# A change to a kernel

A Trainium2 kernel in raw Bass. Each change is traced through the code before it is run; then its result is given, and at the end why.

## The inputs

From the reference program:

~~~python
D_MODEL = 1024
BATCH = 1
SEQ = 256
DEPTH = 1
GRID_W = 64
SSM_HEADS = 16
SSM_HEAD_DIM = 64
SSM_INNER = SSM_HEADS * SSM_HEAD_DIM
SSM_GROUPS = 2
SSM_STATE = 128
SSM_CONV = 5
SSM_CHUNK = 128
CONV_CH = SSM_INNER + 2 * SSM_GROUPS * SSM_STATE
ATTN_HEADS = 8
ATTN_KV_HEADS = 2
ATTN_HEAD_DIM = 128
ATTN_Q_WIDTH = ATTN_HEADS * ATTN_HEAD_DIM
ATTN_KV_WIDTH = ATTN_KV_HEADS * ATTN_HEAD_DIM
ATTN_Q_BLOCK = 128
ROPE_THETA = 10000.0
ROPE_AXIS_DIM = ATTN_HEAD_DIM // 2
N_BRANCHES = 2
Z_END = SSM_INNER
XBC_END = Z_END + CONV_CH
DTF_END = XBC_END + SSM_HEADS
DTB_END = DTF_END + SSM_HEADS
Q_END = DTB_END + ATTN_Q_WIDTH
K_END = Q_END + ATTN_KV_WIDTH
V_END = K_END + ATTN_KV_WIDTH
IN_COLS = V_END + N_BRANCHES * D_MODEL
SPLITS = [Z_END, XBC_END, DTF_END, DTB_END, Q_END, K_END, V_END]
N_EXPERTS = 32
TOP_K = 4
D_EXPERT = D_MODEL
SWIGLU_LIMIT = 7.0
SWIGLU_ALPHA = 1.702
MOE_BLOCK = 128
NORM_EPS = 1e-6
kernel_name = "hybrid_ssd_axial_gqa_moe_encoder"
~~~

The reference program's inputs, by name, type and shape:

~~~text
x: float32 [1, 256, 1024]
g_mix: float32 [1, 1024]
w_in: float32 [1, 1024, 6176]
conv_w: float32 [1, 5, 1536]
conv_b: float32 [1, 1536]
dt_bias_f: float32 [1, 16]
dt_bias_b: float32 [1, 16]
a_log_f: float32 [1, 16]
a_log_b: float32 [1, 16]
d_skip: float32 [1, 16]
g_ssm: float32 [1, 1024]
q_norm_g: float32 [1, 128]
k_norm_g: float32 [1, 128]
w_br_ssm: float32 [1, 1024, 1024]
w_br_attn: float32 [1, 1024, 1024]
w_out: float32 [1, 1024, 1024]
g_ffn: float32 [1, 1024]
w_router: float32 [1, 1024, 32]
b_router: float32 [1, 32]
w_mlp1: float32 [1, 32, 1024, 2048]
b_mlp1: float32 [1, 32, 2048]
w_mlp2: float32 [1, 32, 1024, 1024]
b_mlp2: float32 [1, 32, 1024]
g_final: float32 [1024]
~~~

## The kernel

This version passes the check below. Parts that the changes do not touch are left out, as marked.

~~~python
import math
import concourse.bass as bass
from concourse import mybir
from contextlib import ExitStack
F32 = mybir.dt.float32
I32 = mybir.dt.int32
ALU = mybir.AluOpType
ACT = mybir.ActivationFunctionType
AXX = mybir.AxisListType.X
P = 128
D = 1024
SEQ = 256
TT = SEQ // P
KD = D // P
# ... lines 15 to 19 left out
XBC_TILES = (D + 2 * 2 * NST) // P
# ... lines 21 to 23 left out
XBC0 = D
# ... lines 25 to 27 left out
NE = 32
TOPK = 4
DE = D
LIMIT = 7.0
WARM = 4
ALPHA = 1.702
EPS = 1e-6
CAP = 64
NPASS = SEQ // CAP
# ... lines 37 to 40 left out
UNIT = KD * UW
RING_MIX = 10
SUMS = 4
RING = 16
PAIRS = RING // 2
# ... lines 46 to 52 stand in the diff
U_XBC, U_Z, U_K, U_Q, U_V, U_G, U_BA, U_BS, U_O = 0, 6, 10, 11, 15, 16, 24, 28, 32
N_MIX = 36
R_GMIX, R_GSSM, R_GFFN, R_CB, R_CW = 0, 8, 16, 24, 36
N_ROWS = R_CW + CONV * XBC_TILES
C_ID, C_ONE, C_LE = (P * i for i in range(3))
C_FIRST = 2 * P
C_IOTA = 3 * P
C_GE, C_NEGF, C_ZERO, C_NEGB = (C_IOTA + CAP + P * i for i in range(4))
# ... lines 61 to 64 left out
def shape_constants():
# ... lines 66 to 74 left out
    c[:, C_IOTA:C_IOTA + CAP] = np.arange(1, CAP + 1)[None, :]
# ... lines 76 to 87 left out
def encoder_layer(nc, x, g_mix, w_in, conv_w, conv_b, dt_bias_f, dt_bias_b, a_log_f, a_log_b, d_skip,
                  g_ssm, q_norm_g, k_norm_g, w_br_ssm, w_br_attn, w_out, g_ffn, w_router, b_router,
                  w_mlp1, b_mlp1, w_mlp2, b_mlp2, g_final, consts, out):
    with ExitStack() as ctx:
# ... lines 92 to 103 left out
        def sem(name):
            return ctx.enter_context(nc.semaphore(name))
        bank = [ctx.enter_context(nc.psum_tensor(f"bank{i}", [P, 512], F32)) for i in range(8)]
        ring = sb("ring", [P, RING, UNIT])
# ... lines 108 to 133 left out
        mix_only = sb("mix_only", [P, UNIT], at=place_of["cst"] + 4 * C_GE)
# ... lines 135 to 143 left out
        arena = sb("arena", [P, 10000])
# ... lines 145 to 157 left out
        slotW = arena[:, 0:512].rearrange("p (b t s) -> p b t s", b=2, t=TT)
        x32 = arena[:, 512:1024].rearrange("p (k s) -> p k s", k=KD)
        ga = arena[:, 1024:1536]
        ub = arena[:, 1536:2048]
        act32 = ub.rearrange("p (k s) -> p k s", k=KD)
        wT = arena[0:NE, 9536:9792]
        gfin = arena[:, 2048:3072]
        b2s = arena[0:NE, 2048:3072]
        grow = arena[NE:NE + 1, 2048:3072]
        sg = arena[:, 3072:3584]
        wide = arena[:, 3584:5632]
# ... lines 169 to 174 stand in the diff
                18: hT[:, :, :].rearrange("p k l -> p (k l)"), 19: xres[:, :, :].rearrange("p t d -> p (t d)")}
        lg36 = arena[:, 6912:6984].rearrange("p (t e) -> p t e", t=TT)
        lgt = lg36[:, :, 0:NE]
        left36 = arena[:, 6984:7056].rearrange("p (t e) -> p t e", t=TT)
        top8 = arena[:, 7056:7072].rearrange("p (t e) -> p t e", t=TT)
# ... lines 180 to 182 left out
        slot0 = slotW[:, 1, :, 0:CAP]
        m_leb = sb("m_leb", [P, P], BF16, at=place_of["arena"] + 4 * 9360)
        onesb = sb("onesb", [P, P], BF16, at=place_of["arena"] + 4 * 9424)
        msk = sb("msk", [P, TT, NE], BF16, at=place_of["arena"] + 4 * 9488)
        ssq = sb("ssq", [P, TT, 4], at=place_of["arena"] + 4 * 9520)
        hb1 = sb("hb1", [P, TT, D], BF16, at=place_of["arena"] + 4 * 7184)
        hb2 = sb("hb2", [P, TT, D], BF16, at=place_of["arena"] + 4 * (7184 + 1024))
        hb = (hb1, hb2, hb3)
        slotP = sb("slotP", [P, 2, TT, CAP], BF16, at=place_of["arena"] + 4 * (7184 + 2048))
# ... lines 192 to 195 left out
        ident = cst[:, C_ID:C_ID + P]
# ... lines 197 to 199 left out
        iota = cst[:, C_IOTA:C_IOTA + CAP]
        slot_full = [sem(f"slot_full{i}") for i in range(RING_MIX)]
        pair_full = [sem(f"pair_full{i}") for i in range(PAIRS)]
        half_full = [sem(f"half_full{h}") for h in range(2)]
# ... lines 204 to 235 left out
        w_ready = sem("w_ready"); wT_psum = sem("wT_psum"); wT_ready = sem("wT_ready")
        route_ready = sem("route_ready")
        p_ready = sem("p_ready"); x_psum = sem("x_psum"); x32_ready = sem("x32_ready")
        left_done = sem("left_done"); right_done = sem("right_done")
        left_h = sem("left_h"); right_h = sem("right_h")
        ga_ready = sem("ga_ready"); sg_ready = sem("sg_ready"); actT_ready = sem("actT_ready")
        hs_ready = sem("hs_ready"); t_psum = sem("t_psum")
        pw_psum = sem("pw_psum"); pw_ready = sem("pw_ready")
        hb_ready = sem("hb_ready"); res_ready = sem("res_ready"); ys_ready = sem("ys_ready"); c_psum = sem("c_psum")
        over_full = sem("over_full"); over_place = sem("over_place"); over_x = sem("over_x"); over_xr = sem("over_xr")
        over_h = sem("over_h"); over_ga = sem("over_ga"); over_sg = sem("over_sg"); over_act = sem("over_act")
        over_y = sem("over_y"); over_ys = sem("over_ys"); over_c = sem("over_c")
        over_wT = sem("over_wT"); over_step = sem("over_step"); over_left = sem("over_left")
        fsq_ready = sem("fsq_ready"); fr_ready = sem("fr_ready"); fin_ready = [sem(f"fin_ready{q}") for q in range(4)]
        def mix_slot(n):
            return n % RING_MIX
        def turn(g, first):
            return g - 2 if g >= PAIRS or not first else g
        def pair_at(g, first=False):
            return PAIR_ORDER[turn(g, first) % PAIRS]
        def unit_at(u, first=False):
            if first and u in AWAY:
                return AWAY[u]
            return ring[:, 2 * pair_at(u // 2, first) + u % 2, :]
        def mix_full(eng, n):
            eng.wait_ge(slot_full[mix_slot(n)], 16 * (n // RING_MIX + 1))
        def moe_full(eng, i, u):
            g = u // 2
            eng.wait_ge(pair_full[pair_at(g)], 16 * (turn(g, False) // PAIRS + 1) + i * (16 * BODY * EXP_PAIRS // PAIRS))
        def first_full(eng, u):
# ... lines 266 to 268 left out
            elif g in HALVED and u % 2 == 1:
                eng.wait_ge(half_full[HALVED.index(g)], 16)
            else:
                eng.wait_ge(pair_full[pair_at(g, True)], 16 * (turn(g, True) // PAIRS + 1))
        def unit_used(eng, i, u):
            eng.wait_ge(left_done, i * (BODY * EXP_UNITS) + (u + 1))
            eng.wait_ge(right_done, i * (BODY * EXP_UNITS) + (u + 1))
# ... lines 276 to 293 left out
                return cols(w_br_ssm[0], (n - U_BS) * UW)
            return cols(w_out[0], (n - U_O) * UW)
        w1v = w_mlp1[0].rearrange("e (a p j) n -> e a p (j n)", p=P, j=2)
        w2v = w_mlp2[0].rearrange("e (a p j) n -> e a p (j n)", p=P, j=4)
        def pair_src(e, r):
# ... lines 299 to 304 stand in the diff
            return w_mlp2[0].rearrange("e (a p h j) n -> e a h p (j n)", p=P, h=2, j=2)[e, r - KD // 2, h]
        def pair_dst(p):
            return ring[:, 2 * p:2 * p + 2, :].rearrange("p s n -> p (s n)")
        def k_view(s):
            return ring[:, s, :].rearrange("p (k n) -> p k n", k=KD)
# ... lines 310 to 328 left out
        def _(sp):
            def load_moe(i, g):
                p = pair_at(g)
                sp.dma_start(pair_dst(p), pair_src(i * BODY + g // EXP_PAIRS, g % EXP_PAIRS)).then_inc(pair_full[p], 16)
# ... lines 333 to 354 left out
            def load_first(g):
                p = pair_at(g, True)
                sp.dma_start(pair_dst(p), pair_src(g // EXP_PAIRS, g % EXP_PAIRS)).then_inc(pair_full[p], 16)
            def load_away(u):
                g = u // 2
                sp.dma_start(AWAY[u], half_src(g // EXP_PAIRS, g % EXP_PAIRS, u % 2)).then_inc(away_full, 16)
            sp.wait_ge(y_psum, KD)
            load_away(16)
            for g in range(PAIRS):
                first_free(pair_at(g, True))
# ... lines 365 to 369 left out
            for g in HALVED:
                p = pair_at(g, True)
                for h, done in ((0, pair_full[p]), (1, half_full[HALVED.index(g)])):
                    unit_used(sp, 0, 2 * (turn(g, True) - PAIRS) + h)
                    sp.dma_start(ring[:, 2 * p + h, :], half_src(g // EXP_PAIRS, g % EXP_PAIRS, h)).then_inc(done, 16)
            for g in range(HALVED[-1] + 1, BODY * EXP_PAIRS):
                t = turn(g, True) - PAIRS
                unit_used(sp, 0, 2 * (t + (2 if t >= PAIRS else 0)) + 1)
                load_first(g)
                if t == KD // 2 - 1:
                    sp.wait_ge(rows_done, 1)
                    sp.wait_ge(hb_ready, 1)
                    sp.wait_ge(res_ready, 1)
                    sp.wait_ge(away_full, 16 * 3)
                    load_away(19)
            with sp.Fori(1, NE // BODY - 1) as i:
                for g in range(BODY * EXP_PAIRS):
                    unit_used(sp, i, 2 * (g - PAIRS) + 1)
# ... lines 388 to 400 stand in the diff
                with sp.Fori(0, NE) as e:
                    for r in range(NPASS - 1):
                        sp.wait_ge(over_left, e * (NPASS - 1) + (r + 1))
                        sp.wait_ge(over_y, e * (NPASS - 1) + (r + 1))
                        for q in range(KD // 2):
                            sp.dma_start(pair_dst(q), pair_src(e, q)).then_inc(over_full, 16)
                        sp.wait_ge(over_h, e * (NPASS - 1) + (r + 1))
                        for q in range(2):
                            sp.dma_start(pair_dst(q), pair_src(e, KD // 2 + q)).then_inc(over_full, 16)
# ... lines 410 to 415 left out
        def _(pe):
# ... lines 417 to 420 left out
            for t in range(TT):
                pe.wait_ge(x_in[t], 16)
                for k in range(KD):
                    last = nc.tensor.transpose(bank[2 + k // 2][:, (k % 2) * 256 + t * P:(k % 2) * 256 + (t + 1) * P],
                                               xres[:, t, k * P:(k + 1) * P], ident)
# ... lines 426 to 429 left out
            nc.tensor.transpose(bank[6][:, 0:N_ROWS], prm[0:N_ROWS, :], ident[0:N_ROWS, 0:N_ROWS])
            for j in range(2):
                nc.tensor.transpose(bank[6][:, R_GFFN:R_GFFN + KD].rearrange("p (a j) -> p j a", j=2)[:, j, :], gfr[:, j, :], ident[0:4, 0:4])
            nc.tensor.transpose(bank[6][:, N_ROWS:N_ROWS + 8], dske[:, :], ident[0:8, 0:8]).then_inc(prm_ready, 1)
            pe.wait_ge(xr_ready, 1)
            for t in range(TT):
                last = nc.tensor.matmul(bank[7][:, t * P:(t + 1) * P], stat[:, t:t + 1].to_broadcast([P, P]), ident, start=True, stop=True)
# ... lines 437 to 639 left out
            def rows_in_sums(q, h):
                o = slice(h * 256, (h + 1) * 256)
                return nc.tensor.matmul(bank[SUMS + q][:, o], ident, fin(xres, q)[:, o], start=(h == 0), stop=False, skip_group_check=True)
# ... lines 643 to 654 left out
            def first_gather(k0, k1, b):
                for k in range(k0, k1):
                    for t in range(TT):
                        last = nc.tensor.matmul(bank[b][:, (k - k0) * CAP:(k - k0 + 1) * CAP], xres[:, t, (k // 2) * UW + k % 2:(k // 2 + 1) * UW:2],
                                                slot0[:, t, :], start=(t == 0), stop=(t == TT - 1))
                return last
            def gather(par, b):
                for k in range(KD):
                    for t in range(TT):
                        for part in (2, 1, 0):
                            last = nc.tensor.matmul(bank[b][:, k * CAP:(k + 1) * CAP], hb[part][:, t, k * P:(k + 1) * P],
# ... lines 666 to 674 stand in the diff
                return nc.tensor.matmul(bank[SUMS + q][:, :], wT_[rows, (q // 2) * P:(q // 2 + 1) * P],
                                        ysb[rows, :], start=False, stop=stop, skip_group_check=True)
# ... lines 677 to 692 stand in the diff
                w = unit_at(u, body0)
# ... lines 694 to 724 stand in the diff
                    last = nc.tensor.transpose(bank[3][0:NE, t * P:(t + 1) * P], wtok[:, t, 0:NE], ident)
                last.then_inc(wT_psum, 1)
            def bias_products(t):
                pe.wait_ge(wT_ready, 1)
                for hf in range(2):
# ... lines 730 to 735 left out
            def first_expert():
                pe.wait_ge(pw_ready, 1)
                for q in range(KD):
                    if q in (0, 2):
                        pe.wait_ge(x0_ready, 1 + q // 2)
                    if q == 2:
# ... lines 742 to 748 stand in the diff
                pe.wait_ge(hs_ready, 2)
                transposes(1).then_inc(t_psum, 1)
                pe.wait_ge(route_ready, 1)
                rows_in_sums(3, 0)
                rows_in_sums(3, 1).then_inc(rows_done, 1)
                pe.wait_ge(hb_ready, 3)
# ... lines 755 to 776 stand in the diff
                    if bias_too and q in (3, 5):
# ... lines 778 to 785 stand in the diff
                pe.wait_ge(ys_ready, e)
                for q in range(4):
# ... lines 788 to 797 stand in the diff
            first_expert()
            for c in range(1, BODY):
                expert(0, c, body0=True)
# ... lines 801 to 810 stand in the diff
            again = pe.value_load(over_i[0:1, 0:1], min_val=0, max_val=1)
            with pe.If(again > 0):
                nc.tensor.transpose(bank[3][:, 0:P], ident, ident).then_inc(over_left, 1)
                nc.tensor.transpose(bank[3][:, 0:P], ident, ident).then_inc(over_y, 1)
                with pe.Fori(0, NE) as e:
                    for r in range(NPASS - 1):
                        n = e * (NPASS - 1) + (r + 1)
                        pe.wait_ge(over_place, n)
                        gather(0, 3)
                        slot_transposes(0, 2).then_inc(over_x, 1)
                        pe.wait_ge(over_xr, n)
                        pe.wait_ge(over_full, n * (16 * EXP_PAIRS) - 16 * 2)
                        for k in range(KD):
                            cols_k = ring[:, k, :].rearrange("p (b a c i) -> p b a i c", b=2, a=2, i=4)
                            for m in range(16):
                                o = (m % KD) * CAP
                                last = nc.tensor.matmul(bank[m // 8][:, o:o + CAP],
                                                        cols_k[:, m // KD, m % 2, (m % KD) // 2, :], x32[:, k, :],
# ... lines 829 to 833 left out
                        pe.wait_ge(over_full, n * (16 * EXP_PAIRS))
                        for side in range(2):
                            for k in range(KD):
                                a, i = k // 4, k % 4
                                o = (i % 2) * D + side * 512
                                last = half_product(2, side, act32[:, 2 * i + a, :], ring[:, 2 * a + i // 2, o:o + 512],
                                                    k == 0, k == KD - 1)
                            if side == 0:
# ... lines 842 to 844 left out
                        for q in range(4):
                            last = combine(q, stop=True)
                        last.then_inc(over_c, 1)
        @block.scalar
        def _(act):
# ... lines 850 to 860 left out
            for b in range(2):
                act.wait_ge(xT_psum, 3 + b)
                nc.scalar.activation(hT[:, 4 + 2 * b:6 + 2 * b, :], bank[4 + b][:, :].rearrange("p (k l) -> p k l", k=2),
                                     ACT.Copy).then_inc(xT_high, 1)
            act.wait_ge(prm_ready, 1)
            nc.scalar.activation(prmT[:, :], bank[6][:, 0:N_ROWS + 8], ACT.Copy).then_inc(prm_taken, 1)
            act.dma_start(b1raw, b_mlp1[0]).then_inc(b1_in, 16)
            act.dma_start(wdt[:, :, :], w_in[0].rearrange("(k p) n -> p k n", p=P)[:, :, DT0:DT0 + 2 * NH]).then_inc(wdt_in, 16)
            at = 0
            for v in (dt_bias_f, dt_bias_b, a_log_f, a_log_b, b_router, k_norm_g, q_norm_g):
                act.dma_start(vec[:, at:at + v.shape[1]], v[0].partition_broadcast(P)).then_inc(vec_in, 16)
# ... lines 872 to 875 left out
            def b1_copy():
                act.wait_ge(prm_ready, 2)
                nc.scalar.activation(b1T[:, :, :], bank[7][:, :].rearrange("p (m e) -> p e m", m=16), ACT.Copy).then_inc(prm_taken, 1)
# ... lines 879 to 881 left out
            for u in range(6):
# ... lines 883 to 887 left out
                nc.scalar.activation(xp[:, u % 2, :, PAD:PAD + SEQ], bank[(U_XBC + u) % 2][:, :].rearrange("p (m l) -> p m l", m=2),
                                     ACT.Copy).then_inc(unit_taken, 1)
# ... lines 890 to 898 left out
            for b in range(4):
                act.wait_ge(xN_psum, b + 1)
                t = b // 2
                nc.scalar.activation(hN[:, t, (b % 2) * 512:(b % 2 + 1) * 512], bank[2 + b][:, :], ACT.Copy).then_inc(xN_ready, 1)
            for g in range(2):
                act.wait_ge(cb_psum, g + 1)
                nc.scalar.activation(cb[:, g, :, :], bank[6 + g][:, :].rearrange("p (i l) -> p i l", i=TT), ACT.Copy).then_inc(cb_ready, 1)
            act.wait_ge(dt_in, 1)
            act.wait_ge(vec_in, 16 * 7)
            nc.scalar.activation(dtu[:, :, :], dta[:, :, :], ACT.Exp, scale=-1.0).then_inc(dt_exp, 1)
            nc.scalar.activation(alog_b, alog_b, ACT.Exp).then_inc(dt_exp, 1)
            def qk_square(v, n):
                act.wait_ge(unit_done, n + 1)
                nc.scalar.activation(qk[:, :, v * 256:(v + 1) * 256], bank[n % 2][:, :].rearrange("p (t c) -> p t c", t=TT),
                                     ACT.Copy).then_inc(unit_taken, 1)
                act.wait_ge(unit_taken, n + 1)
                nc.scalar.activation(roped[:, :, v * 256:(v + 1) * 256], qk[:, :, v * 256:(v + 1) * 256], ACT.Square).then_inc(qsq_ready, 1)
            def qT_copy(v):
                act.wait_ge(qT_psum, v + 1)
                dst = kT if v == 0 else qT[:, 2 * v - 2:2 * v, :]
                nc.scalar.activation(dst, bank[2 + v % 4][:, :].rearrange("p (h l) -> p h l", h=2), ACT.Copy).then_inc(qT_ready, 1)
# ... lines 920 to 922 left out
            nc.scalar.activation(acsT[:, :], bank[7][0:96, 256:512], ACT.Copy).then_inc(acsT_ready, 1)
# ... lines 924 to 928 left out
            nc.scalar.activation(vN[:, :, :], bank[U_V % 2][:, :].rearrange("p (t c) -> p t c", t=TT), ACT.Copy).then_inc(unit_taken, 1)
# ... lines 930 to 945 left out
            for g in range(8):
                act.wait_ge(unit_done, U_G + g + 1)
                nc.scalar.activation(sig[:, 2 * g:2 * g + 2, :], bank[(U_G + g) % 2][:, :].rearrange("p (m l) -> p m l", m=2),
                                     ACT.Tanh, scale=0.5).then_inc(unit_taken, 1)
# ... lines 950 to 952 left out
                nc.scalar.activation(probT[:, :, :], bank[5][:, :].rearrange("p (i q) -> p i q", i=TT), ACT.Copy).then_inc(probT_ready, 1)
# ... lines 954 to 957 left out
                nc.scalar.activation(qT[:, g, :], bank[6][:, 0:256], ACT.Copy).then_inc(o_ready, 1)
# ... lines 959 to 962 left out
                nc.scalar.activation(xbcT[:, g, :], xbcT[:, g, :], ACT.Copy, scale=prmT[:, R_GSSM + g:R_GSSM + g + 1]).then_inc(yg_ready, 1)
            act.wait_ge(ssq_psum, 1)
            nc.scalar.activation(stat[:, 34:36], bank[7][:, 256:288].rearrange("p (t a) -> p a t", t=TT)[:, 0, :],
                                 ACT.Copy, bias=EPS, scale=1.0 / D).then_inc(ssq_ready, 1)
            act.wait_ge(rB_psum, 1)
            nc.scalar.activation(rB, bank[7][:, 256:512], ACT.Copy).then_inc(rB_ready, 1)
# ... lines 969 to 974 left out
            nc.scalar.activation(x1T[:, KD - 1, :], bank[0][:, 0:256], ACT.Copy,
                                 scale=prmT[:, R_GFFN + KD - 1:R_GFFN + KD]).then_inc(x1T_last, 1)
            act.wait_ge(x1r_ready, 1)
            for t in range(TT):
                last = nc.scalar.activation(in_row_order(hb1[:, t, :]), by_row_pairs(xres[:, t, :]), ACT.Copy, scale=stat[:, 20 + t:21 + t])
            last.then_inc(hb_ready, 1)
# ... lines 981 to 984 left out
            act.wait_ge(res_ready, 1)
            nc.scalar.activation(hb2[:, :, :], wide, ACT.Copy).then_inc(hb_ready, 1)
            act.wait_ge(res_ready, 2)
            nc.scalar.activation(hb3[:, :, :], wide, ACT.Copy).then_inc(hb_ready, 1)
            act.wait_ge(hb_ready, 3)
# ... lines 990 to 996 stand in the diff
                    nc.scalar.activation(wT[:, :], bank[3][0:NE, 0:SEQ], ACT.Copy).then_inc(wT_ready, 1)
# ... lines 998 to 1026 stand in the diff
                with act.Fori(0, NE) as e:
                    for r in range(NPASS - 1):
                        n = e * (NPASS - 1) + (r + 1)
                        act.wait_ge(over_x, n)
                        nc.scalar.activation(slotWT, bank[2][:, 0:256], ACT.Copy).then_inc(over_wT, 1)
                        act.wait_ge(over_ga, n)
                        nc.scalar.activation(sg, ga, ACT.Sigmoid, scale=ALPHA).then_inc(over_sg, 1)
                        act.wait_ge(over_left, n + 1)
                        act.wait_ge(over_y, n + 1)
                        nc.scalar.activation(ysb, bank[2][:, :], ACT.Copy).then_inc(over_ys, 1)
                        act.wait_ge(over_c, n)
            for q in range(4):
                act.wait_ge(c_psum, q + 1)
                nc.scalar.activation(wide[:, q * 512:(q + 1) * 512], bank[SUMS + q][:, :], ACT.Square, accum_out=stat[:, 28 + q:29 + q]).then_inc(fsq_ready, 1)
            for t in range(TT):
# ... lines 1042 to 1044 left out
                nc.scalar.activation(fin(hN, q), fin(hN, q), ACT.Copy, scale=stat[:, 36 + t:37 + t]).then_inc(fin_ready[q], 1)
        @block.gpsimd
        def _(pool):
# ... lines 1048 to 1053 left out
            def rsqrt_mean(o, n, count):
                link(nc.gpsimd.tensor_scalar(stat[:, o:o + n], stat[:, o:o + n], 1.0 / count, EPS, ALU.mult, ALU.add))
                return nc.gpsimd.tensor_tensor(stat[:, o:o + n], stat[:, o:o + n], stat[:, 40:40 + n], ALU.pow)
            pool.wait_ge(xsq_ready, 2)
            rsqrt_mean(0, TT, D).then_inc(xr_ready, 1)
# ... lines 1059 to 1061 left out
            for g in range(8):
                pool.wait_ge(ysq_ready, g + 1)
                nc.gpsimd.tensor_tensor(sqacc, sqacc, sqb, ALU.add).then_inc(ysq_added, 1)
# ... lines 1065 to 1068 left out
            rsqrt_mean(20, TT, D).then_inc(x1r_ready, 1)
# ... lines 1070 to 1075 left out
        def _(dve):
# ... lines 1077 to 1080 left out
            V.tensor_copy(dske[:, :].rearrange("j (h p) -> j h p", h=2),
                          dskr[:, :].unsqueeze(2).to_broadcast([8, 2, HD])).then_inc(dsk_ready, 1)
# ... lines 1083 to 1095 left out
            V.tensor_tensor(sel[:, :], sel[:, :], cst[0:96, C_ID + 64:C_ID + 96], ALU.add).then_inc(sel_ready, 1)
# ... lines 1097 to 1128 left out
            def rope(v):
# ... lines 1130 to 1134 left out
                V.tensor_reduce(ss, new, AXX, ALU.add).then_inc(qr_ready, 1)
# ... lines 1136 to 1149 left out
                V.tensor_tensor(new, new, tmp, ALU.add).then_inc(roped_ready, 1)
# ... lines 1151 to 1162 left out
            def seg_mask(g):
                for hh in range(2):
# ... lines 1165 to 1172 left out
                    V.scalar_tensor_tensor(e[:, 512:768], b[:, 256:512], b1, cst[:, C_ZERO:C_ZERO + 256], ALU.add, ALU.add).then_inc(seg_masked, 1)
# ... lines 1174 to 1204 left out
            for g in range(8):
# ... lines 1206 to 1209 left out
                V.scalar_tensor_tensor(xbcT[:, g, :], xbcT[:, g, :], prmT[:, N_ROWS + g:N_ROWS + g + 1], bank[7][:, 0:256],
                                       ALU.mult, ALU.add).then_inc(yz_ready, 1)
# ... lines 1212 to 1217 left out
            for u in range(4):
                n = U_BA + u
                dve.wait_ge(unit_done, n + 1)
                V.scalar_tensor_tensor(hT[:, 2 * u:2 * u + 2, :], sig[:, KD + 2 * u:KD + 2 * u + 2, :], 1.0,
                                       bank[n % 2][:, :].rearrange("p (m l) -> p m l", m=2), ALU.add, ALU.mult).then_inc(unit_taken, 1)
# ... lines 1223 to 1229 left out
            for u in range(4):
# ... lines 1231 to 1236 left out
                V.tensor_tensor(hT[:, 2 * u:2 * u + 2, :], hT[:, 2 * u:2 * u + 2, :], s, ALU.add).then_inc(mix_ready, 1)
# ... lines 1238 to 1243 left out
            V.memset(slotWT, 0.0).then_inc(pw_ready, 1)
# ... lines 1245 to 1247 left out
            for u in range(4):
# ... lines 1249 to 1251 left out
                V.scalar_tensor_tensor(x_, bank[n % 2][:, :].rearrange("p (t c) -> p t c", t=TT), 0.5, x_,
                                       ALU.mult, ALU.add).then_inc(unit_taken, 1)
# ... lines 1254 to 1256 left out
            V.tensor_reduce(stat[:, 20:22], ssq[:, :, :], AXX, ALU.add).then_inc(x1sum_ready, 1)
# ... lines 1258 to 1280 left out
            last.then_inc(p_ready, 1)
# ... lines 1282 to 1291 left out
            def first_residual(t):
                dve.wait_ge(hb_ready, 1)
# ... lines 1294 to 1302 left out
            first_residual(1).then_inc(res_ready, 1)
            dve.wait_ge(x_psum, 1)
            first_tokens(4, KD, 3).then_inc(x32_ready, 1)
            link(V.tensor_reduce(cnt[:, 0:1], bank[7][:, 2 * NE:3 * NE], AXX, ALU.max))
            link(V.tensor_scalar(cnt[:, 1:2], cnt[:, 0:1], float(CAP), None, ALU.is_gt))
            V.tensor_copy(over_i[:, :], cnt[:, 1:2]).then_inc(route_ready, 1)
            dve.wait_ge(w_ready, 1)
            for t in range(TT):
                for hf in range(2):
                    V.tensor_scalar(slotW[:, 0, t, hf * CAP:(hf + 1) * CAP], iota, rankm[:, t, 0:1], wtok[:, t, 0:1],
                                    ALU.is_equal, ALU.mult)
            dve.wait_ge(hb_ready, 2)
            dve.wait_ge(res_ready, 1)
            V.tensor_tensor(hs3, hs3, hb2[:, :, :], ALU.subtract).then_inc(res_ready, 1)
            def place(e, c, shift=0):
                for t in range(TT):
                    rk = rankm[:, t, bass.ds(e, 1)]
                    wk = wtok[:, t, bass.ds(e, 1)]
                    if shift:
                        link2(V.tensor_scalar(shifted[:, t:t + 1], rk, -float(shift), None, ALU.add))
                        rk = shifted[:, t:t + 1]
                    V.tensor_scalar(slotP[:, c % 2, t, :], iota, rk, None, ALU.is_equal)
                    V.tensor_scalar(slotW[:, c % 2, t, 0:CAP], iota, rk, wk, ALU.is_equal, ALU.mult)
                    last = V.tensor_scalar(slotW[:, c % 2, t, CAP:P], iota, rk, wk, ALU.is_equal, ALU.mult)
                return last
# ... lines 1328 to 1334 stand in the diff
                g_, u_, s_ = side(ga), side(ub), side(sg)
# ... lines 1336 to 1342 stand in the diff
                dve.wait_ge(ga_ready, 2 * e + (h + 1))
                step(V.scalar_tensor_tensor(u_, u_, 1.0, g_, ALU.add, ALU.mult))
                dve.wait_ge(sg_ready, 2 * e + (h + 1))
                V.tensor_tensor(u_, u_, s_, ALU.mult).then_inc(actT_ready, 1)
            def gate_up(step, e, ga_sem):
                bias = b1T[:, bass.ds(e, 1), :].rearrange("p a m -> p (a m)")
                V.tensor_tensor(ga.rearrange("p (m s) -> p m s", m=KD), bank[0][:, :].rearrange("p (m s) -> p m s", m=KD),
                                bias[:, 0:KD].unsqueeze(2).to_broadcast([P, KD, CAP]), ALU.add)
                step(V.tensor_tensor(ub.rearrange("p (m s) -> p m s", m=KD), bank[1][:, :].rearrange("p (m s) -> p m s", m=KD),
                                     bias[:, KD:2 * KD].unsqueeze(2).to_broadcast([P, KD, CAP]), ALU.add))
                V.tensor_scalar(ga, ga, LIMIT, None, ALU.min).then_inc(ga_sem, 1)
                step(V.tensor_scalar(ub, ub, LIMIT, -LIMIT, ALU.min, ALU.max))
                step(V.scalar_tensor_tensor(ub, ub, 1.0, ga, ALU.add, ALU.mult))
            def expert(i, c, final):
                e = i * BODY + c
                step = chain(dve, moe_dve_step, e * LINKS)
                if not final:
# ... lines 1360 to 1366 stand in the diff
                assert step.count[0] == LINKS
            LINKS = 2 * 4
            with dve.Fori(0, NE // BODY - 1) as i:
                for c in range(BODY):
                    expert(i, c, False)
            for c in range(BODY - 1):
                expert(NE // BODY - 1, c, False)
            expert(NE // BODY - 1, BODY - 1, True)
            OSTEPS = TT + 3
            dve.wait_ge(route_ready, 1)
            again = dve.value_load(over_i[0:1, 0:1], min_val=0, max_val=1)
            with dve.If(again > 0):
                with dve.Fori(0, NE) as e:
                    for r in range(NPASS - 1):
                        n = e * (NPASS - 1) + (r + 1)
                        link2 = chain(dve, over_step, e * (OSTEPS * (NPASS - 1)) + r * OSTEPS)
                        place(e, 0, (r + 1) * CAP).then_inc(over_place, 1)
# ... lines 1384 to 1388 left out
                        V.tensor_tensor(ub, ub, sg, ALU.mult).then_inc(over_act, 1)
# ... lines 1390 to 1392 left out
            for t in range(TT):
                dve.wait_ge(c_psum, 2 * t + 2)
# ... lines 1395 to 1399 left out
_INS = ["x", "g_mix", "w_in", "conv_w", "conv_b", "dt_bias_f", "dt_bias_b", "a_log_f", "a_log_b", "d_skip",
        "g_ssm", "q_norm_g", "k_norm_g", "w_br_ssm", "w_br_attn", "w_out", "g_ffn", "w_router", "b_router",
        "w_mlp1", "b_mlp1", "w_mlp2", "b_mlp2", "g_final"]
_OUT = ((1, SEQ, D), "float32")
# ... lines 1404 to 1421 left out
~~~

## The check

Each version is built for the chip and then run in the instruction-level simulator with its race detector on. The run must end, and the outputs must be finite and agree with the reference within bounds. A version can fail by a data race, a semaphore race, a deadlock, NaN or inf, wrong values, a read of memory that it has not written, or a refusal by the build. The simulator fills memory that was never written with NaN and refuses most reads of bytes that still belong to an earlier tile.

## Change 1, to the kernel above

~~~diff
--- before.py
+++ after.py
@@ -46,7 +46,6 @@
 PAIR_ORDER = (7, 3, 4, 0, 6, 5, 1, 2)
 EXP_UNITS = 12
 EXP_PAIRS = EXP_UNITS // 2
-SPLIT_PAIRS = (KD // 2 - 1, EXP_PAIRS - 1)
 HALVED = (PAIRS + 2, PAIRS + 3)
 BODY = 4
 BF16 = mybir.dt.bfloat16
@@ -169,6 +168,8 @@
         hb3 = sb("hb3", [P, TT, D], BF16, at=place_of["arena"] + 4 * 3584)
         hs = arena[:, 4608:5632]
         ysb = arena[:, 5632:6144]
+        ub_last = arena[:, 6144:6656]
+        act32_last = ub_last.rearrange("p (k s) -> p k s", k=KD)
         slotWT = arena[:, 6656:6912]
         lastWT = arena[:, 9536:9792]
         AWAY = {16: mix_only[:, :], 17: hN[:, :, :].rearrange("p t d -> p (t d)"),
@@ -299,6 +300,16 @@
             if r < KD // 2:
                 return w1v[bass.ds(e, 1), r, :, :].rearrange("a p n -> (a p) n")
             return w2v[bass.ds(e, 1), r - KD // 2, :, :].rearrange("a p n -> (a p) n")
+        def row_src(e, r, h, j):
+            return w_mlp2[0].rearrange("e (a p h j) n -> e a h j p n", p=P, h=2, j=2)[e, r - KD // 2, h, j]
+        def last_src(g):
+            up, down = KD // 2, EXP_PAIRS - KD // 2
+            if g < 2 * EXP_PAIRS:
+                return NE - BODY + g // EXP_PAIRS, g % EXP_PAIRS
+            g -= 2 * EXP_PAIRS
+            if g < 2 * up:
+                return NE - 2 + g // up, g % up
+            return NE - 2 + (g - 2 * up) // down, up + (g - 2 * up) % down
         def half_src(e, r, h):
             if r < KD // 2:
                 return w_mlp1[0].rearrange("e (a p j) n -> e a j p n", p=P, j=2)[e, r, h]
@@ -388,13 +399,14 @@
                     load_moe(i, g)
             for g in range(BODY * EXP_PAIRS):
                 unit_used(sp, NE // BODY - 1, 2 * (g - PAIRS) + 1)
-                r = g - (BODY - 1) * EXP_PAIRS
-                if r in SPLIT_PAIRS:
-                    p = pair_at(g)
-                    sp.dma_start(ring[:, 2 * p, :], half_src(NE - 1, r, 0)).then_inc(pair_full[p], 16)
-                    sp.dma_start(ring[:, 2 * p + 1, :], half_src(NE - 1, r, 1)).then_inc(half_full[SPLIT_PAIRS.index(r)], 16)
+                p = pair_at(g)
+                e, r = last_src(g)
+                if g == BODY * EXP_PAIRS - 1:
+                    sp.dma_start(ring[:, 2 * p, :], half_src(e, r, 0)).then_inc(pair_full[p], 16)
+                    for j in range(2):
+                        sp.dma_start(ring[:, 2 * p + 1, j * D:(j + 1) * D], row_src(e, r, 1, j)).then_inc(half_full[j], 16)
                 else:
-                    load_moe(NE // BODY - 1, g)
+                    sp.dma_start(pair_dst(p), pair_src(e, r)).then_inc(pair_full[p], 16)
             sp.wait_ge(route_ready, 1)
             again = sp.value_load(over_i[0:1, 0:1], min_val=0, max_val=1)
             with sp.If(again > 0):
@@ -666,9 +678,9 @@
                                                     slotP[:, par, t, :], start=(t == 0 and part == 2),
                                                     stop=(t == TT - 1 and part == 0))
                 return last
-            def slot_transposes(par, b):
+            def slot_transposes(par, b, at=0):
                 for t in range(TT):
-                    last = nc.tensor.transpose(bank[b][:, t * P:(t + 1) * P], slotW[:, par, t, :], ident)
+                    last = nc.tensor.transpose(bank[b][:, at + t * P:at + (t + 1) * P], slotW[:, par, t, :], ident)
                 return last
             def combine(q, stop=False, wT_=slotWT):
                 rows = slice((q % 2) * CAP, (q % 2 + 1) * CAP)
@@ -677,16 +689,8 @@
             def half_product(b, side, tokens, w, start, stop):
                 return nc.tensor.matmul(bank[b][side * CAP:(side + 1) * CAP, :], tokens, w,
                                         start=start, stop=stop, skip_group_check=True)
-            def last_full(q):
-                if q // 2 in SPLIT_PAIRS and q % 2 == 1:
-                    pe.wait_ge(half_full[SPLIT_PAIRS.index(q // 2)], 16 * 2)
-                else:
-                    moe_full(pe, NE // BODY - 1, (BODY - 1) * EXP_UNITS + q)
-            def up_unit(i, c, q, final=False, body0=False):
-                u = c * EXP_UNITS + q
-                if final:
-                    last_full(q)
-                elif body0:
+            def up_unit(i, u, q, up=0, body0=False):
+                if body0:
                     first_full(pe, u)
                 else:
                     moe_full(pe, i, u)
@@ -694,31 +698,29 @@
                 for b in range(2):
                     for side, half_done, unit_half in ((0, left_h, left_done), (1, right_h, right_done)):
                         n = 2 * b + side
-                        mm = half_product(b, side, x32[:, q, :], w[:, n * 512:(n + 1) * 512], q == 0, q == KD - 1)
+                        mm = half_product(up + b, side, x32[:, q, :], w[:, n * 512:(n + 1) * 512], q == 0, q == KD - 1)
                         if b == 0 and q == KD - 1:
                             mm.then_inc(half_done, 1)
                         if b == 1:
                             mm.then_inc(unit_half, 1)
-            def down_unit(i, c, q, final=False, body0=False):
-                u = c * EXP_UNITS + q
-                j = q - KD
-                if final:
-                    last_full(q)
-                elif body0:
+            def down_unit(i, u, j, to=2, act_=act32, rows_apart=False, body0=False):
+                if body0:
                     first_full(pe, u)
-                else:
+                elif not rows_apart:
                     moe_full(pe, i, u)
                 w = unit_at(u, body0)
                 for ii in range(2):
+                    if rows_apart:
+                        pe.wait_ge(half_full[ii], 16 * 2)
                     for side, unit_half in ((0, left_done), (1, right_done)):
                         o = ii * D + side * 512
-                        mm = half_product(2, side, act32[:, 2 * (2 * (j % 2) + ii) + j // 2, :], w[:, o:o + 512],
+                        mm = half_product(to, side, act_[:, 2 * (2 * (j % 2) + ii) + j // 2, :], w[:, o:o + 512],
                                           j == 0 and ii == 0, j == 3 and ii == 1)
                         if ii == 1:
                             mm.then_inc(unit_half, 1)
-            def transposes(b):
+            def transposes(b, up=0):
                 for j in range(4):
-                    last = nc.tensor.transpose(bank[b][:, j * P:(j + 1) * P], hs[:, b * 512 + j * P:b * 512 + (j + 1) * P], ident)
+                    last = nc.tensor.transpose(bank[up + b][:, j * P:(j + 1) * P], hs[:, b * 512 + j * P:b * 512 + (j + 1) * P], ident)
                 return last
             def weights_T():
                 for t in range(TT):
@@ -742,7 +744,7 @@
                         first_gather(4, KD, 3).then_inc(x_psum, 1)
                     if q == 4:
                         pe.wait_ge(x32_ready, 1)
-                    up_unit(0, 0, q, body0=True)
+                    up_unit(0, q, q, body0=True)
                 rows_in_sums(2, 1)
                 pe.wait_ge(hs_ready, 1)
                 transposes(0).then_inc(t_psum, 1)
@@ -755,22 +757,21 @@
                 pe.wait_ge(p_ready, 2)
                 gather(1, 3).then_inc(x_psum, 1)
                 down_units(0, 0, body0=True)
-            def down_units(i, c, final=False, body0=False):
+            def down_units(i, c, body0=False):
                 e = i * BODY + c
-                for q in range(KD, EXP_UNITS):
-                    if q == KD:
+                for j in range(4):
+                    if j == 0:
                         pe.wait_ge(actT_ready, 2 * e + 1)
-                    elif q == KD + 2:
+                    elif j == 2:
                         pe.wait_ge(actT_ready, 2 * e + 2)
-                        if not final:
-                            slot_transposes(c % 2, 1).then_inc(pw_psum, 1)
-                    down_unit(i, c, q, final, body0)
-            def expert(i, c, final=False, body0=False, bias_too=False, gain_too=False):
+                        slot_transposes(c % 2, 1).then_inc(pw_psum, 1)
+                    down_unit(i, c * EXP_UNITS + KD + j, j, body0=body0)
+            def expert(i, c, body0=False, bias_too=False, gain_too=False):
                 e = i * BODY + c
                 pe.wait_ge(pw_ready, e + 1)
                 pe.wait_ge(x32_ready, e + 1)
                 for q in range(KD):
-                    up_unit(i, c, q, final, body0)
+                    up_unit(i, c * EXP_UNITS + q, q, body0=body0)
                     if bias_too and q == 1:
                         pe.wait_ge(late_in, 16 * 3)
                         weights_T()
@@ -778,8 +779,6 @@
                         bias_products(q // 4)
                     if gain_too and q in (1, 3):
                         gain_rows(q // 2)
-                    if final and q == 5:
-                        slot_transposes(c % 2, 3).then_inc(pw_psum, 1)
                 for b in range(2):
                     pe.wait_ge(hs_ready, 2 * e + (b + 1))
                     transposes(b).then_inc(t_psum, 1)
@@ -788,10 +787,47 @@
                     combine(q)
                 if gain_too:
                     pe.wait_ge(gfin_ready, 2)
-                if not final:
-                    pe.wait_ge(p_ready, e + 2)
-                    gather((c + 1) % 2, 3).then_inc(x_psum, 1)
-                down_units(i, c, final, body0)
+                pe.wait_ge(p_ready, e + 2)
+                gather((c + 1) % 2, 3).then_inc(x_psum, 1)
+                down_units(i, c, body0)
+            def last_two():
+                i, e = NE // BODY - 1, NE - 2
+                u0 = (BODY - 2) * EXP_UNITS
+                pe.wait_ge(pw_ready, e + 1)
+                pe.wait_ge(x32_ready, e + 1)
+                for q in range(KD):
+                    up_unit(i, u0 + q, q)
+                for b in range(2):
+                    pe.wait_ge(hs_ready, 2 * e + (b + 1))
+                    transposes(b).then_inc(t_psum, 1)
+                pe.wait_ge(ys_ready, e)
+                for q in range(4):
+                    combine(q)
+                pe.wait_ge(p_ready, e + 2)
+                gather((e + 1) % 2, 3).then_inc(x_psum, 1)
+                pe.wait_ge(x32_ready, e + 2)
+                for q in range(KD):
+                    up_unit(i, u0 + KD + q, q, up=2)
+                    if q == 2:
+                        pe.wait_ge(actT_ready, 2 * e + 2)
+                        slot_transposes(e % 2, 1).then_inc(pw_psum, 1)
+                        slot_transposes((e + 1) % 2, 1, at=256).then_inc(pw_psum, 1)
+                for b in range(2):
+                    pe.wait_ge(hs_ready, 2 * (e + 1) + (b + 1))
+                    transposes(b, up=2).then_inc(t_psum, 1)
+                for j in range(4):
+                    down_unit(i, u0 + 2 * KD + j, j, to=0)
+                pe.wait_ge(pw_ready, NE + 1)
+                for j in range(4):
+                    if j == 0:
+                        pe.wait_ge(actT_ready, 2 * NE - 1)
+                    elif j == 2:
+                        pe.wait_ge(actT_ready, 2 * NE)
+                    down_unit(i, u0 + 2 * KD + 4 + j, j, to=1, act_=act32_last, rows_apart=(j == 3))
+                    if j == 0:
+                        pe.wait_ge(ys_ready, NE - 1)
+                        for q in range(4):
+                            combine(q)
             pe.wait_ge(p_ready, 1)
             first_gather(0, 2, 3).then_inc(x0_psum, 1)
             first_gather(2, 4, 2).then_inc(x0_psum, 1)
@@ -801,10 +837,10 @@
             with pe.Fori(1, NE // BODY - 1) as i:
                 for c in range(BODY):
                     expert(i, c)
-            for c in range(BODY):
-                expert(NE // BODY - 1, c, final=(c == BODY - 1), bias_too=(c == 0), gain_too=(c == 1))
+            for c in range(BODY - 2):
+                expert(NE // BODY - 1, c, bias_too=(c == 0), gain_too=(c == 1))
+            last_two()
             pe.wait_ge(ys_ready, NE)
-            pe.wait_ge(pw_ready, NE + 1)
             for q in range(4):
                 combine(q, stop=True, wT_=lastWT).then_inc(c_psum, 1)
             pe.wait_ge(route_ready, 1)
@@ -990,7 +1026,21 @@
             nc.scalar.activation(stat[:, 24:25], stat[:, 40:41], ACT.Sigmoid)
             act.dma_start(b2s, b_mlp2[0]).then_inc(late_in, 16)
             act.dma_start(grow, g_final).then_inc(late_in, 16)
-            def expert(i, c, final=False, bias_too=False, gain_too=False):
+            def hidden_copies(i, e, u, up=0):
+                act.wait_ge(left_h, e + 1)
+                act.wait_ge(right_h, e + 1)
+                nc.scalar.activation(hs[:, 0:512].rearrange("q (i p) -> q i p", i=4),
+                                     bank[up][:, :].rearrange("q (p i) -> q i p", i=4), ACT.Copy).then_inc(hs_ready, 1)
+                unit_used(act, i, u)
+                nc.scalar.activation(hs[:, 512:1024].rearrange("q (i p) -> q i p", i=4),
+                                     bank[up + 1][:, :].rearrange("q (p i) -> q i p", i=4), ACT.Copy).then_inc(hs_ready, 1)
+            def gate_sigmoids(e):
+                for h in range(2):
+                    act.wait_ge(ga_ready, 2 * e + (h + 1))
+                    nc.scalar.activation(sg.rearrange("p (i a s) -> p i a s", i=4, a=2)[:, :, h, :],
+                                         ga.rearrange("p (i a s) -> p i a s", i=4, a=2)[:, :, h, :], ACT.Sigmoid,
+                                         scale=ALPHA).then_inc(sg_ready, 1)
+            def expert(i, c, bias_too=False, gain_too=False):
                 e = i * BODY + c
                 if bias_too:
                     act.wait_ge(wT_psum, 1)
@@ -998,29 +1048,32 @@
                 for h in range(2 if gain_too else 0):
                     act.wait_ge(gain_psum, h + 1)
                     nc.scalar.activation(gfin[:, h * 512:(h + 1) * 512], bank[3][:, :], ACT.Copy, scale=float(D) ** 0.5).then_inc(gfin_ready, 1)
-                def slot_copy():
-                    act.wait_ge(pw_psum, e + 1)
-                    nc.scalar.activation(lastWT if final else slotWT, bank[3 if final else 1][:, 0:256], ACT.Copy).then_inc(pw_ready, 1)
-                act.wait_ge(left_h, e + 1)
-                act.wait_ge(right_h, e + 1)
-                nc.scalar.activation(hs[:, 0:512].rearrange("q (i p) -> q i p", i=4),
-                                     bank[0][:, :].rearrange("q (p i) -> q i p", i=4), ACT.Copy).then_inc(hs_ready, 1)
-                unit_used(act, i, c * EXP_UNITS + KD - 1)
-                nc.scalar.activation(hs[:, 512:1024].rearrange("q (i p) -> q i p", i=4),
-                                     bank[1][:, :].rearrange("q (p i) -> q i p", i=4), ACT.Copy).then_inc(hs_ready, 1)
-                for h in range(2):
-                    act.wait_ge(ga_ready, 2 * e + (h + 1))
-                    nc.scalar.activation(sg.rearrange("p (i a s) -> p i a s", i=4, a=2)[:, :, h, :],
-                                         ga.rearrange("p (i a s) -> p i a s", i=4, a=2)[:, :, h, :], ACT.Sigmoid,
-                                         scale=ALPHA).then_inc(sg_ready, 1)
-                slot_copy()
+                hidden_copies(i, e, c * EXP_UNITS + KD - 1)
+                gate_sigmoids(e)
+                act.wait_ge(pw_psum, e + 1)
+                nc.scalar.activation(slotWT, bank[1][:, 0:256], ACT.Copy).then_inc(pw_ready, 1)
                 unit_used(act, i, c * EXP_UNITS + EXP_UNITS - 1)
                 nc.scalar.activation(ysb, bank[2][:, :], ACT.Copy).then_inc(ys_ready, 1)
+            def last_two():
+                i, e = NE // BODY - 1, NE - 2
+                u0 = (BODY - 2) * EXP_UNITS
+                hidden_copies(i, e, u0 + KD - 1)
+                gate_sigmoids(e)
+                act.wait_ge(pw_psum, e + 2)
+                nc.scalar.activation(slotWT, bank[1][:, 0:256], ACT.Copy).then_inc(pw_ready, 1)
+                nc.scalar.activation(lastWT, bank[1][:, 256:512], ACT.Copy).then_inc(pw_ready, 1)
+                hidden_copies(i, e + 1, u0 + 2 * KD - 1, up=2)
+                gate_sigmoids(e + 1)
+                unit_used(act, i, u0 + 2 * KD + 3)
+                nc.scalar.activation(ysb, bank[0][:, :], ACT.Copy).then_inc(ys_ready, 1)
+                unit_used(act, i, BODY * EXP_UNITS - 1)
+                nc.scalar.activation(ysb, bank[1][:, :], ACT.Copy).then_inc(ys_ready, 1)
             with act.Fori(0, NE // BODY - 1) as i:
                 for c in range(BODY):
                     expert(i, c)
-            for c in range(BODY):
-                expert(NE // BODY - 1, c, final=(c == BODY - 1), bias_too=(c == 0), gain_too=(c == 1))
+            for c in range(BODY - 2):
+                expert(NE // BODY - 1, c, bias_too=(c == 0), gain_too=(c == 1))
+            last_two()
             act.wait_ge(route_ready, 1)
             again = act.value_load(over_i[0:1, 0:1], min_val=0, max_val=1)
             with act.If(again > 0):
@@ -1328,7 +1381,7 @@
             def tokens_in(b):
                 return V.tensor_tensor(x32, bank[b][:, :].rearrange("p (k s) -> p k s", k=KD),
                                        prmT[:, R_GFFN:R_GFFN + KD].unsqueeze(2).to_broadcast([P, KD, CAP]), ALU.mult)
-            def activations(step, e, h):
+            def activations(step, e, h, up=0, ub=ub):
                 bias = b1T[:, bass.ds(e, 1), :].rearrange("p a m -> p (a m)")
                 def side(x):
                     return x.rearrange("p (i a s) -> p i a s", i=4, a=2)[:, :, h, :]
@@ -1336,7 +1389,7 @@
                 for o, b in ((g_, 0), (u_, 1)):
                     bias_h = bias[:, b * KD:(b + 1) * KD].rearrange("p (i a) -> p i a", a=2)[:, :, h:h + 1]
                     dve.wait_ge(t_psum, 2 * e + (b + 1))
-                    step(V.tensor_tensor(o, side(bank[b][:, :]), bias_h.to_broadcast([P, 4, CAP]), ALU.add))
+                    step(V.tensor_tensor(o, side(bank[up + b][:, :]), bias_h.to_broadcast([P, 4, CAP]), ALU.add))
                     if b == 0:
                         V.tensor_scalar(g_, g_, LIMIT, None, ALU.min).then_inc(ga_ready, 1)
                 step(V.tensor_scalar(u_, u_, LIMIT, -LIMIT, ALU.min, ALU.max))
@@ -1360,7 +1413,7 @@
                     dve.wait_ge(pw_ready, e + 1)
                     place(e + 1, c + 1).then_inc(p_ready, 1)
                 for h in range(2):
-                    activations(step, e, h)
+                    activations(step, e, h, *((2, ub_last) if final else ()))
                 if not final:
                     dve.wait_ge(x_psum, e + 2)
                     tokens_in(3).then_inc(x32_ready, 1)
~~~

### Trace

1. Hunks in order.
- `SPLIT_PAIRS` removed; new `ub_last = arena[:, 6144:6656]`, `act32_last`.
- New `row_src`, `last_src`; SP's last body loads in a new order, the final pair in three DMAs (`pair_full`, `half_full[0..1]`).
- `slot_transposes` gains `at`; `last_full` removed; `up_unit`, `down_unit`, `transposes` take a unit index and bank offsets.
- PE `last_two`: experts 30 and 31 interleaved over banks 0 to 3; `pw_ready >= NE + 1` moved earlier.
- ACT `hidden_copies`, `gate_sigmoids`, `last_two`: `hs`, `sg`, `slotWT`, `lastWT`, `ysb`.
- DVE `activations` takes `up` and `ub`; expert 31 uses banks 2, 3 and `ub_last`.

2. Load order. `up` = 4, `down` = 2, i = 7.
- g = 0..11: experts 28, 29. g = 12..15: (30, 0..3), units 24..31. g = 16..19: (31, 0..3), units 32..39.
- g = 20, 21: (30, 4), (30, 5), units 40..43. g = 22, 23: (31, 4), (31, 5), units 44..47.
- PE uses `u0` = 24: up units 24..31 and 32..39, down units 40..43 and 44..47. These match, and every unit still raises `left_done` and `right_done` once in index order, so `unit_used(sp, 7, 2 * (g - PAIRS) + 1)` still frees the right slot.

3. Final pair. Unit 46 (j = 2) waits by `moe_full` on `pair_full[pair_at(23)]`, which gets one increment of 16 for g = 23 as for any pair. Unit 47 waits `half_full[ii] >= 32`: 16 from the `HALVED` loop plus 16 from `row_src`, the same total as the removed `last_full`. `row_src` is `[128, 1024]`, row j of `half_src`'s `(j n)`, and lands at `j * D`, which `o = ii * D + side * 512` reads. The counts agree.

4. `ub_last` lies between `ysb` (ends 6144) and `slotWT` (starts 6656). DVE writes `u_` of half h from bank 3 before any read; PE reads indices `2 * (...) + j // 2`, so half 0 for j = 0, 1 after `actT_ready >= 63` and half 1 after `>= 64`. Other users of those bytes, if any, are in left-out lines. `ub` keeps expert 30's values, read by units 40..43 after `actT_ready >= 62` at q = 2.

5. Banks 2 and 3 for expert 31's up units.
- Bank 2 last held expert 29's output; its copy raises `ys_ready` to 30, and PE passed `pe.wait_ge(ys_ready, e)` with e = 30.
- Bank 3 holds the gather; `tokens_in(3)` raises `x32_ready` to 32 and PE waits `e + 2` = 32 first.
- `hidden_copies(i, 31, 39, up=2)` waits `left_h`, `right_h >= 32` and `unit_used` 39. `transposes(b, up=2)` wait `hs_ready >= 63, 64`. ACT's rewrite of `hs` follows matmuls issued after expert 30's transposes; the Trainium skill, TensorE: Matmul & The Clock Gate, states that matmuls start and end in program order. Both banks are ordered.

6. Bank 1 and the slot copies.
- Slot transposes follow `actT_ready >= 62`, after DVE's last read of bank 1. `slotW[:, 1]` comes from `place(31, 3)`, covered by `p_ready >= 32`.
- `pw_psum` runs 30, 31, 32; ACT waits `e + 2` = 32.
- `pw_ready`: 1 from the memset, 31 after expert 29's copy, then 32 and 33. PE waits 33 before `to=1` writes bank 1. DVE's wait for e = 30 is 31, reachable.
- The `slotWT` rewrite follows `pw_psum` 32, which rides on a transpose issued after expert 29's combines. `lastWT` overlays `wT`, last read at expert 28's `bias_products`.

7. Bank 0 with `to=0`: last read by DVE for expert 30, covered by `actT_ready >= 62`. ACT reads it after `unit_used` 43. No conflict there.

8. First `ysb` copy of ACT `last_two` (bank 0). The previous readers are the combines of expert 29, issued before units 32..43; `unit_used(act, 7, 43)` covers them. It raises `ys_ready` to 31, and PE combines after unit 44 behind `ys_ready >= NE - 1`. ACT reaches this copy after `gate_sigmoids(31)`, which needs `ga_ready` 63, 64 from DVE, which needs only `t_psum` 63, 64 and `sg_ready` 63. None depends on PE's later waits, so no cycle forms.

9. Second `ysb` copy (bank 1). Can it overwrite `ysb` while expert 30's combines read it? It waits `unit_used(act, 7, 47)`, raised by unit 47's matmuls, issued after the four combines; by the order of step 5 they are complete. The earlier ACT write is ordered through `ys_ready` 31, PE, `left_done`.

10. Does the jump from 31 to 32 blur the wait `ys_ready >= 31`? The increment to 32 needs unit 47, which PE issues after passing that wait. For `pw_ready`, increments 32 and 33 come from one engine; PE waits 33. DVE's wait at 31 precedes `place(31)`, which `pw_psum` 32 depends on. Each wait has one meeting increment.

11. `ga` and `sg` across experts 30 and 31. Does DVE's write of `ga` for 31 overtake ACT's sigmoid of 30? DVE already waited `sg_ready >= 61, 62`. ACT's `sg` write for 31 waits `ga_ready >= 63`, raised by a DVE instruction after `t_psum >= 63`; that transpose follows PE's wait `actT_ready >= 62`, carried by the last reader of `sg`. Ordered through PE.

12. `x32`. DVE rewrites it after `x_psum >= 32`, from the gather issued after expert 30's up units. Expert 31's up units read it after `x32_ready >= 32`; nothing rewrites it in the final expert.

13. Accumulation flags. Units 32..39 write banks 2, 3 with `start` at q = 0; the interleaved transposes go to bank 1. Units 44..47 accumulate in bank 1, sides on partitions 0..63 and 64..127; the interleaved combines write banks `SUMS + q` = 4..7. The Trainium skill, PSUM — Partial Sum Buffer, confines the clearing to the bank and quadrants written, so no open group is disturbed.

14. Row tiles. `combine(q)` alternates rows 0..63 and 64..127 into separate banks 4..7; its new neighbours, units 44 and 45, write bank 1. No bank is shared between row tiles at these points.

15. Removed waits. `last_full` is replaced per step 3. `pw_ready >= 33` before the final combine now stands earlier on PE's own queue, so `lastWT` is ready. The final combine follows `ys_ready >= 32`. The overflow branch writes bank 3 after route checks; DVE's last read of bank 3 is covered by `actT_ready >= 64`, and ACT's last read of bank 1 by `ys_ready >= 32`.

16. Weighing. No count disagrees and no unordered access appears in the printed lines. The riskiest new access is the second write of `ysb` against expert 30's combines, closed by `unit_used(act, i, BODY * EXP_UNITS - 1)`; next is the reuse of bank 1, closed by `pe.wait_ge(pw_ready, NE + 1)`. The forecast is a pass.

Verdict before the run: it passes the check (chance of passing: 85 in 100).

### Result

The version passed the check. It also gave the right result on a Trainium2 chip.

## Why change 1 passed

A near version failed with a data race:

~~~text
PsumBankConflict: PSUM bank conflict (core 0): DVE READ(bank1) and the earlier Activation READ(bank1) both use PSUM bank 1, partitions 0-31, and nothing orders them: the earlier instruction is Activation instruction #352 and engine DVE is only synchronized with Activation instructions through #351.
Prior Instruction I-4427 : ACT Activation wait:S[right_done]>=384 out=[dt.float32@arena_75_set+5632:[[10000, 128], [1, 256]]] in=[dt.float32@bank1_set:[[512, 128], [1, 256]], 0, 1, 0] func=ActivationFunctionType.Copy  update:S[ys_ready]++1
[cut]
~~~

From that version to this one:

~~~diff
--- before.py
+++ after.py
@@ -243,5 +243,5 @@
         hs_ready = sem("hs_ready"); t_psum = sem("t_psum")
         pw_psum = sem("pw_psum"); pw_ready = sem("pw_ready")
-        hb_ready = sem("hb_ready"); res_ready = sem("res_ready"); ys_ready = sem("ys_ready"); ysr_ready = sem("ysr_ready"); c_psum = sem("c_psum")
+        hb_ready = sem("hb_ready"); res_ready = sem("res_ready"); ys_ready = sem("ys_ready"); c_psum = sem("c_psum")
         over_full = sem("over_full"); over_place = sem("over_place"); over_x = sem("over_x"); over_xr = sem("over_xr")
         over_h = sem("over_h"); over_ga = sem("over_ga"); over_sg = sem("over_sg"); over_act = sem("over_act")
@@ -842,5 +842,4 @@
             last_two()
             pe.wait_ge(ys_ready, NE)
-            pe.wait_ge(ysr_ready, 1)
             for q in range(4):
                 combine(q, stop=True, wT_=lastWT).then_inc(c_psum, 1)
@@ -1069,5 +1068,5 @@
                 nc.scalar.activation(ysb, bank[0][:, :], ACT.Copy).then_inc(ys_ready, 1)
                 unit_used(act, i, BODY * EXP_UNITS - 1)
-                nc.scalar.activation(ysb[:, 0:256], bank[1][:, 0:256], ACT.Copy).then_inc(ys_ready, 1)
+                nc.scalar.activation(ysb, bank[1][:, :], ACT.Copy).then_inc(ys_ready, 1)
             with act.Fori(0, NE // BODY - 1) as i:
                 for c in range(BODY):
@@ -1427,6 +1426,4 @@
                 expert(NE // BODY - 1, c, False)
             expert(NE // BODY - 1, BODY - 1, True)
-            unit_used(dve, NE // BODY - 1, BODY * EXP_UNITS - 1)
-            V.tensor_copy(ysb[:, 256:512], bank[1][:, 256:512]).then_inc(ysr_ready, 1)
             OSTEPS = TT + 3
             dve.wait_ge(route_ready, 1)
~~~

The most delicate place is bank 1 at the end of `last_two`. It takes both slot transposes, then expert 31's down products (`to=1`), and is then emptied into `ysb`. `pe.wait_ge(pw_ready, NE + 1)` holds the products until both slot copies have finished. The last read before the overflow branch is one ScalarE copy, `nc.scalar.activation(ysb, bank[1][:, :], ACT.Copy)`, behind `unit_used(act, i, BODY * EXP_UNITS - 1)`, a count of 7 × 48 + 48 = 384. Outside the overflow branch, VectorE's last read of bank 1 is expert 30's, finished before `actT_ready` reaches 62.

The near version split that copy. ScalarE read `bank[1][:, 0:256]` and VectorE read `bank[1][:, 256:512]`, each waiting only on the same unit count, neither on the other. The message names the ScalarE side: I-4427, `right_done >= 384`, 256 columns, updating `ys_ready`. The message is cut before the DVE instruction; it reports a DVE read of bank 1, and the removed `V.tensor_copy` is the only such read that the diff takes out.

The rule stands in the message and in the Trainium skill, PSUM — Partial Sum Buffer: two engines may not use one bank and quadrant at once, even for two reads of disjoint columns. That page reports an error status and wrong reads on trn2; no chip run of the near version is shown. With a single reader the pair does not exist.

The trace in hindsight. The forecast was right. Steps 6, 8, 9 and 15 decided it: they ordered the accesses to bank 1 and `ysb`, and step 16 named both as the riskiest places. The trace did not state that the final read is safe because one engine makes it, which is what the near version shows. Step 4 left open whether left-out lines use the bytes of `ub_last`; the passing check shows no clash there. Steps 3 and 6 took their starting counts from printed lines, the `HALVED` loop for `half_full` and the memset for `pw_ready`, and assumed that left-out lines add no further increments.

To carry over. When a change reuses a PSUM bank for a new purpose or splits its evacuation, list every engine that touches that bank and quadrant, and find a semaphore between each pair. Two reads of disjoint columns in one bank and quadrant by ScalarE and VectorE, both waiting only on the same TensorE count and neither on the other, still conflict.
